# A change to a kernel

A Trainium2 kernel in raw Bass. Each change is traced through the code before it is run; then its result is given, and at the end why.

## The inputs

From the reference program:

~~~python
D_MODEL = 2048
BATCH = 1
SEQ = 256
DEPTH = 2
HEAD_DIM = 128
N_HEADS = D_MODEL // HEAD_DIM
A_Q_HEADS = N_HEADS // 2
A_KV_HEADS = A_Q_HEADS // 4
A_HALF_WINDOW = 128
B_HEADS = N_HEADS - A_Q_HEADS
B_CONFIGS = ((128, 1), (512, 4), (2048, 16))
C_HEADS = N_HEADS
GRID_W = 64
NA_KH = 8
NA_KW = 16
RMS_EPS = 1e-5
NEG = -1e30
A_Q_COLS = A_Q_HEADS * HEAD_DIM
A_KV_COLS = A_KV_HEADS * HEAD_DIM
B_COLS = B_HEADS * HEAD_DIM
AB_WIDTH = A_Q_COLS + B_COLS
AB_SPLITS = (A_Q_COLS,
             A_Q_COLS + A_KV_COLS,
             A_Q_COLS + 2 * A_KV_COLS,
             A_Q_COLS + 2 * A_KV_COLS + B_COLS,
             A_Q_COLS + 2 * A_KV_COLS + 2 * B_COLS,
             A_Q_COLS + 2 * A_KV_COLS + 3 * B_COLS)
AB_IN_COLS = A_Q_COLS + 2 * A_KV_COLS + 3 * B_COLS + AB_WIDTH
C_WIDTH = C_HEADS * HEAD_DIM
C_IN_COLS = 4 * C_WIDTH
DEPTH_2 = 1
POOL_WINDOWS = (2, 4, 8, 16)
POOL_GROUPS = 4
POOL_GROUP_DIM = D_MODEL // 16
GDN_HEAD_DIM = 128
GDN_CONV = 4
def setup_inputs(seed=0):
    out = dict(first_inputs(seed))
    for name, value in second_inputs(seed + 1).items():
        if name != "x":
            out[name + "_2"] = value
    return out
def setup_inputs(seed=0):
    import zlib
    import numpy as np
    out = dict(_drawn_inputs(seed))
    spreads = {}
    factors = {'ln_ab': 7.675,
     'sink_a': 4.877,
     'ln_c': 8.0,
     'rpb_c': 4.262,
     'norm1_w_2': 3.823,
     'pool_b_2': 64.0,
     'gdn_norm_w_2': 23.605,
     'lru_conv_b_2': 10.573,
     'lru_ba_2': 200.0,
     'lru_bx_2': 198.16,
     'norm2_w_2': 12.386,
     'final_norm_w_2': 22.687,
     'pool_scale_2': 7.782}
    for name, (base, spread) in spreads.items():
        noise = np.random.default_rng([zlib.crc32(name.encode()), seed]).standard_normal(out[name].shape)
        drawn = base * np.exp(spread * noise) if base else spread * noise
        out[name] = __import__('jax').numpy.asarray(drawn.astype(out[name].dtype))
    for name, factor in factors.items():
        out[name] = (out[name] * factor).astype(out[name].dtype)
    return out
~~~

## The kernel

This version passes the check below. Parts that the changes do not touch are left out, as marked.

~~~python
from contextlib import ExitStack
import concourse.bass as bass
from concourse import mybir
F32, FR = mybir.dt.float32, mybir.dt.float32r
ALU, ACT, AX_X = mybir.AluOpType, mybir.ActivationFunctionType, mybir.AxisListType.X
P = 128
S = 256
D = 2048
NT = S // P
NK = D // P
PANEL = 512
QK = 4
# ... lines 13 to 68 left out
def program(nc, a):
    ctx = ExitStack()
    with ctx:
# ... lines 72 to 82 left out
        ident = sb("ident", [P, P])
# ... lines 84 to 97 left out
        acc = ctx.enter_context(nc.psum_tensor("acc", [P, 2, 2 * PANEL], F32))
        aux = ctx.enter_context(nc.psum_tensor("aux", [P, 4, PANEL], F32))
# ... lines 100 to 144 left out
        x_back_mm, x_back, x_even = sem("x_back_mm"), sem("x_back"), sem("x_even")
# ... lines 146 to 150 left out
            sem(n) for n in ("gw_high", "gw_low", "gates_out", "gates_turned"))
        ff_conv, ff_gelu, ff_scaled, ff_val, ff_split, final_landed = (
            sem(n) for n in ("ff_conv", "ff_gelu", "ff_scaled", "ff_val", "ff_split", "final_landed"))
        T = lambda b: work[:, 2 * b:2 * b + 2, :]
        E = lambda b: work[:, 4 + 2 * b:6 + 2 * b, :]
        PT = lambda b: work[:, 8 + 2 * b:10 + 2 * b, :]
        AB_K = lambda n: 16 + n // 4 if n < 8 else n + 12 if n < 12 else n + 16
        AB_V = lambda n: 18 + n // 4 if n < 8 else n + 16 if n < 12 else n + 20
        key_tile = lambda layer, n: n + 16 if layer else AB_K(n)
        value_tile = lambda layer, n: n + 32 if layer else AB_V(n)
        needs = lambda layer, n: AT_C + 3 * (n // 4) + 3 if layer else AB_NEEDS[n // 4]
        Vn = lambda b: work[:, 20 + b, :].rearrange("p (k d) -> p k d", k=NT)
        bias = lambda b: work[:, 22 + 2 * b:24 + 2 * b, :]
        cmask = work[:, 26:28, :]
        flat_work, flat_aux = work[:].rearrange("p a s -> p (a s)"), aux[:].rearrange("p a s -> p (a s)")
        def windows(flat, tile):
            at, skip = (tile * S, 0) if tile == 0 else (tile * S - 192, 192)
            return flat[:, at:at + 2 * (S + KEYS_AT)].rearrange("p (t s) -> p t s", t=NT)[:, :, skip:skip + KEYS]
        window = lambda t: slice(t * KEYS_AT, t * KEYS_AT + KEYS)
        keys_of = lambda layer, t: window(t) if layer else slice(0, S)
        by_column = lambda v: v.rearrange("p (r c) -> p c r", r=GRID_H)
        in_columns = lambda v: v.rearrange("p (c r) -> p c r", r=GRID_H)
        from_columns = lambda v: v.rearrange("p a (c r) -> p a r c", r=GRID_H)
        in_rows = lambda v: v.rearrange("p a (r c) -> p a r c", r=GRID_H)
        ss, var, std, rstd = small[:, 0:2], small[:, 2:4], small[:, 4:6], small[:, 6:8]
        parts = gates[:, 156:164].rearrange("p (t i) -> p t i", t=NT)
        parts_f = gates[:, 164:172].rearrange("p (t i) -> p t i", t=NT)
        ss_f, two_var, two_std, two_rstd = small[:, 20:22], small[:, 8:12], small[:, 12:16], small[:, 16:20]
        mx = lambda b: small[:, 8 + 8 * b:10 + 8 * b]
        nm = lambda b: small[:, 10 + 8 * b:12 + 8 * b]
        rs = lambda b: small[:, 12 + 8 * b:14 + 8 * b]
        es = lambda b: small[:, 14 + 8 * b:16 + 8 * b]
        den = lambda b: small[:, 24 + 4 * b:26 + 4 * b]
        rden = lambda b: small[:, 26 + 4 * b:28 + 4 * b]
        xt = proj[:, 48:64, :]
        lnf = proj[:, 48:56, :].rearrange("p a s -> p (a s)")
        final_gain = work[:, 16:24, :].rearrange("p a s -> p (a s)")
        by_token = lambda v: v.rearrange("p (t a) s -> p t (a s)", t=NT)
        x_f = by_token(proj[:, 0:16, :])
        late = lambda m: ff_x[:, 4 * m:4 * m + 4, :, :].rearrange("p k a s -> p k (a s)")
        LAST = slice((N_OUT - 1) * PANEL, N_OUT * PANEL)
        LEFT, PIECES = slice(0, 768), (slice(768, 1408), slice(1408, D))
        scaled_tokens = lambda n: token_scale[:].unsqueeze(1).broadcast_to([P, n, S])
        wide = lambda v: v.rearrange("p k n -> p (k n)").rearrange("p (k n) -> p k n", n=S)
        flipped = lambda p, by_token: sum(p > v for v in by_token) % 2
        ahead = lambda p, by_token: sum(p > v for v in by_token)
        by_head = lambda bank, t: acc[:, bank, t * PANEL:(t + 1) * PANEL].rearrange("p (a d) -> p a d", a=4)
        turned_v = lambda layer, n: layer == 0 and n == 0
        token_v = lambda layer, n: proj[:, value_tile(layer, n), :].rearrange("p (k d) -> p k d", k=NT)
        halves = lambda h: acc[:, h, :].rearrange("p (j a s) -> p j a s", j=2, a=2)
        tiles = lambda first, n: proj[:, first:first + n, :]
        blocks = lambda first, n: proj[:, first:first + n // 2, :].rearrange("p a (b s) -> p (a b) s", b=2)
        wblocks = lambda first, n: work[:, first:first + n // 2, :].rearrange("p a (b s) -> p (a b) s", b=2)
        consts = wblocks(20, 16)
        const = lambda i: consts[:, i, :]
        lru_w = wblocks(6, 12)
        counts = work[:, 12:16, :]
        pool_a, pool_b = work[:, 16:20, :], work[:, 0:3, :]
        gate_w = small[:, 64:256]
        flat_proj = proj[:].rearrange("p a s -> p (a s)")
        first_gain = flat_proj[:, 48 * S - NK:48 * S]
        gw_hi, gw_lo = ff_hi[:, 0, 0:192], ff_hi[:, 1, 0:192]
        gates_t = work[0:12, 5, :]
        inv_norm = lambda x: small[:, 8 + 8 * x:16 + 8 * x]
        eps = small[:, 62:63]
        by_head_tile = lambda v: v.rearrange("p (h t) -> p t h", t=NT)
        inv_q, inv_k = small[:, 8:20], by_head_tile(small[:, 20:32])
        go_norm, inv_q2 = small[:, 64:76], small[:, 76:88]
        decay_rows = lambda h: wblocks(26 + h % 2, 2)
        a_log, dt_bias, exp_a_log, c_neg, c_pos = (small[:, 32 + 6 * i:38 + 6 * i] for i in range(5))
        by_tile = lambda v: v.rearrange("p (t h) -> p t h", t=NT)
        g_x, g_u, g_w, g_eq, g_q, g_rc = (gates[:, 18 * i:18 * i + 18] for i in range(6))
        g_log, g_beta, g_cum, g_ncum = (by_tile(gates[:, 108 + 12 * i:120 + 12 * i]) for i in range(4))
        g_rest, g_nbeta = gates[:, 18:24], by_tile(gates[:, 36:48])
        g_beta1, g_beta2 = by_tile(gates[:, 54:66]), by_tile(gates[:, 66:78])
        bV = blocks(SPARE0, 12)
        gB, gX, gXT = blocks(Q0, 12), blocks(K0, 12), blocks(V0, 12)
        gU = blocks(CONV0 + 12, 12)
        gBm, gW1 = blocks(CONV0, 12), blocks(GR0, 12)
        gram = lambda h: wblocks(2 * h, 4)
# ... lines 231 to 237 stand in the diff
        odd = lambda v, r: blocks_of(v, r)[:, :, :, 1, :]
        packed = lambda v, r: v.rearrange("p m (n b) -> p m n b", b=2 << r)
        x_bank = lambda g: acc_bank(0) if g == 0 else aux[:, 3, :]
        v_bank = lambda g: acc_bank((1, 0, 2)[g])
        def row_of(vector, n):
            return bass.AP(tensor=vector.tensor, offset=0, ap=[[0, P], [1, n]])
        block = ctx.enter_context(nc.Block())
        def paired(eng, n, body, straight=1):
            for i in range(straight):
                body(i, i % 2)
            pairs = (n - straight) // 2
            if pairs:
                with eng.Fori(0, pairs) as r:
                    body(2 * r + straight, straight % 2)
                    body(2 * r + (straight + 1), straight % 2 ^ 1)
            if n % 2 == 0:
                body(n - 1, 1)
        @block.sync
        def _(sp):
            def load(gp, dst, src, chunks=range(4)):
                for c in chunks:
                    sp.wait_ge(lo_ready, 4 * gp - 3 + c)
                    sp.dma_start(dst(c), src(c)).then_inc(raw_landed[c], 16)
            def up_piece(w, col):
                return lambda c: w[c % 2 * (D // 2):(c % 2 + 1) * (D // 2), bass.ds(col + c // 2 * S, S)
                                   ].rearrange("(k p) n -> p k n", p=P)
            def load_up(gp, w, col):
                load(gp, lambda c: wide(raw[:, c]), up_piece(w, col))
            def load_down(gp, w, col, row0=0, chunks=range(4)):
                load(gp, lambda c: raw[:, c], lambda c: w[bass.ds(row0 + c * 512, 512), bass.ds(col, PANEL)
                                                         ].rearrange("(k p) n -> p k n", p=P), chunks)
            def outs(w, gp0):
                with sp.Fori(0, N_OUT) as q:
                    load_down(q + gp0, w, q * PANEL)
            x_rows = a["x"].rearrange("(t p) d -> p t d", p=P)
            def load_x(i):
                cols = slice(i * PANEL, (i + 1) * PANEL)
                sp.dma_start(resid[:, :, cols], x_rows[:, :, cols]).then_inc(x_landed[i], 16)
            def load_middle():
                for out, src in (
                        (work[:, 20:26, :], a["mid_consts"]),
                        (consts[:, M_POOLW:M_POOLW + POOL_G, :], a["pool_w_2"].rearrange("g c d -> c g d")),
                        (lru_w[:, 0:LRU_B, :], a["lru_wa_2"].rearrange("g c d -> c g d")),
                        (lru_w[:, LRU_B:2 * LRU_B, :], a["lru_wx_2"].rearrange("g c d -> c g d")),
                        (counts, a["counts"])):
                    sp.dma_start(out, src).then_inc(mid_landed, 16)
            def load_small():
                for out, src in (
                        (gate_w.rearrange("p (k n) -> p k n", k=NK),
                         a["w_in_2"][:, IN2_GATES:IN2_GATES + 12].rearrange("(k p) n -> p k n", p=P)),
                        (a_log, row_of(a["gdn_a_log_2"], GDN_H)),
                        (dt_bias, row_of(a["gdn_dt_bias_2"], GDN_H))):
                    sp.dma_start(out, src).then_inc(mid_landed, 16)
            def load_first(c, k0, n, landed):
                row = c * 512 + k0 * P
                sp.dma_start(raw[:, c, k0:k0 + n, :],
                             a["w_in_ab"][row:row + n * P, AB_PANELS[0][0]:AB_PANELS[0][0] + PANEL
                                          ].rearrange("(k p) n -> p k n", p=P)).then_inc(landed, 16)
            def load_xt(i):
                sp.dma_start(xt[:, 4 * i:4 * i + 4, :],
                             a["xt"][i * PANEL:(i + 1) * PANEL, :].rearrange("(k p) s -> p k s", p=P)
                             ).then_inc(xt_landed[i], 16)
            for k in range(QK):
                load_first(0, k, 1, piece_landed[k] if k < QK - 1 else raw_landed[0])
            for i in range(1, 3):
                load_xt(i)
                load_first(i, 0, 2, piece_landed[i + 2])
                load_first(i, 2, 2, raw_landed[i])
            load_xt(3)
            load_first(3, 0, QK, raw_landed[3])
            sp.dma_start(ident[:], a["ident"]).then_inc(ident_landed, 16)
            first_up = lambda chunks: load(1, lambda c: wide(raw[:, c]), up_piece(a["w_in_ab"], AB_PANELS[1][0]), chunks)
            first_up((0,))
            load_x(0)
            load_x(1)
            first_up((1,))
            load_x(2)
            load_x(3)
            for i in range(3):
                rows = a[f"rows{i}"]
# ... lines 318 to 366 left out
        def _(act):
# ... lines 368 to 593 left out
            def middle():
                f = nc.scalar.activation
                bank4 = lambda v: v.rearrange("p (a b) -> p a b", a=4)
# ... lines 597 to 602 left out
                def turned_inverse(g):
                    act.wait_ge(x_turned, g + 1)
                    copy(gXT[:, 4 * g:4 * g + 4, :], bank4(x_bank(g))).then_inc(x_copied, 1)
# ... lines 606 to 612 left out
                def first_product(r, g):
                    act.wait_ge(w1_ready, 3 * r + g + 1)
                    copy(gW1[:, 4 * g:4 * g + 4, :], bank4(aux[:, g, :])).then_inc(w1_out, 1)
                def packed_product(r, g):
                    act.wait_ge(w1_ready, 3 * r + g + 1)
                    copy(gW1[upper, 4 * g:4 * g + 4, upper], bank4(aux[upper, g, 0:2 * P])).then_inc(w1_out, 1)
                def even_columns(r, g):
                    act.wait_ge(x_next, 3 * r + g - 2)
                    copy(packed(gBm[:, 4 * g:4 * g + 4, lower], r), even(gXT[:, 4 * g:4 * g + 4, :], r)).then_inc(x_even, 1)
# ... lines 622 to 639 left out
                for g in range(3):
                    act.wait_ge(w1_ready, 3 * 5 + g + 1)
                    copy(gW1[upper, 4 * g:4 * g + 4, lower], bank4(aux[:, g, :])[upper, :, lower]).then_inc(w1_out, 1)
# ... lines 643 to 788 left out
        def _(dve):
# ... lines 790 to 850 left out
            def diagonal(k, scale):
                if k > 0:
                    dve.wait_ge(scale_mm, k)
                tt(scale_diag[:], ident[:].unsqueeze(1).broadcast_to([P, NT, P]),
# ... lines 855 to 964 left out
            def low(layer, j):
                dve.wait_ge(y_hi, 4 * layer + j + 1)
                four = slice(4 * j, 4 * j + 4)
                out, y, hi = ff_lo[:, four, :], proj[:, four, :], ff_hi[:, four, :].bitcast(F32)
# ... lines 969 to 1090 left out
                            ins = stt(gB[:, 2 * h + t, :], cum(t), -1.0, const(M_NAT), ALU.mult, ALU.add)
                    ins.then_inc(decay_arg, 1)
                if 6 <= p < 9 and c == 1:
                    if p == 6:
                        dve.wait_ge(pool_mm, 1)
                    else:
                        dve.wait_ge(decay_cum, p - 6)
                    for h in (2 * (p - 6), 2 * (p - 6) + 1):
                        for t in range(NT):
                            ins = ts(decay_rows(h)[:, t, :], const(M_LE), g_log[:, t, h:h + 1], None, ALU.mult)
                    ins.then_inc(decay_in, 1)
                if 6 <= p < 9 and c == 3:
                    x = p - 6
                    dve.wait_ge(ss_ready, x + 1)
                    ts(inv_norm(x), aux[:, 1, 8 * x:8 * x + 8], 1e-6, None, ALU.add).then_inc(ss_eps, 1)
                if p >= 7 and c == 1:
                    x = p - 7
                    dve.wait_ge(ss_root, x + 1)
                    chain.link(nc.vector.reciprocal(inv_norm(x), inv_norm(x)))
                    if x == 1:
                        chain.link(ts(inv_q, inv_q, SCALE, None, ALU.mult))
                        chain.link(tt(inv_q2, inv_q, inv_q, ALU.mult))
                        chain.link(ts(inv_q2, inv_q2, 1.0 / P, None, ALU.mult))
                    if x == 2:
                        chain.link(tt(g_beta1, g_beta, inv_k, ALU.mult))
                        chain.link(tt(g_beta2, g_beta1, inv_k, ALU.mult))
                        ts(g_nbeta, g_beta2, -1.0, None, ALU.mult).then_inc(beta_ready, 1)
                if 20 <= at < 38 and at != 23:
                    conv_qkv(at - 20)
                if at == 22:
                    conv_qkv(3)
            def middle():
                four = lambda v, g: v[:, 4 * g:4 * g + 4, :]
                bank4 = lambda v: v.rearrange("p (a b) -> p a b", a=4)
                def masked_gram(h):
                    dve.wait_ge(gram_ready, h + 1)
                    dots = aux[:, 2 + h % 2, :].rearrange("p (a b) -> p a b", a=4)
                    chain.link(tt(gram(h)[:, 3, :], dots[:, 3, :], gram(h)[:, 1, :], ALU.mult))
                    tt(gram(h)[:, 0:3, :], dots[:, 0:3, :], gram(h)[:, 0:3, :], ALU.mult)
                    for t in range(NT):
                        ins = stt(gB[:, 2 * h + t, :], aux[:, h % 2, S + t * P:S + (t + 1) * P],
                                  g_beta2[:, t, h:h + 1], gB[:, 2 * h + t, :], ALU.mult, ALU.mult)
                    ins.then_inc(gram_masked, 1)
                def mask(g, level, done):
                    tt(four(gBm, g), four(gB, g), const(level).unsqueeze(1).broadcast_to([P, 4, P]), ALU.mult
                       ).then_inc(done, 1)
                def first_inverse(g):
                    dve.wait_ge(level_first, g + 1)
                    tt(four(gX, g), ident[:].unsqueeze(1).broadcast_to([P, 4, P]), four(gBm, g), ALU.subtract
                       ).then_inc(x_init, 1)
                dve.wait_ge(decay_exp, 3)
                for h in range(4):
                    masked_gram(h)
                first_inverse(0)
                masked_gram(4)
                masked_gram(5)
                first_inverse(1)
                dve.wait_ge(gram_masked, GDN_H)
                mask(2, M_LEVEL, level_first)
                dve.wait_ge(x_init, 2)
                mask(1, M_LEVEL + 1, by_vector)
                first_inverse(2)
                dve.wait_ge(x_init, 3)
                mask(2, M_LEVEL + 1, by_vector)
                dve.wait_ge(w_used, 4 * AT_OUT2)
                to_tile(4 * IN2_PANELS[N_IN2 - 1], 1, LOW_IN2 + N_IN2 - 1)
                split(AT_OUT2, 1)
                def better(r, last=False, amid=None):
                    for g in range(3):
                        dve.wait_ge(z_ready_inv, 3 * r + g + 1)
                        if r == 0:
                            tt(four(gXT, g), four(gXT, g), bank4(aux[:, g, :]), ALU.subtract).then_inc(x_next, 1)
                        else:
                            cols = odd(four(gXT, g), r)
                            tt(cols, cols, packed(bank4(aux[:, g, :])[:, :, upper], r), ALU.subtract).then_inc(x_next, 1)
                    if amid:
                        amid()
                    for g in range(3):
                        dve.wait_ge(x_back_mm, 3 * r + g + 1)
                        if last:
# ... lines 1171 to 1177 stand in the diff
                dve.wait_ge(mid_hi, 1)
                better(0, amid=lambda: low_of(tiles(U0, POOL_G), 0, POOL_G))
                better(1, amid=lambda: low_of(tiles(XR0, LRU_B), POOL_G + GDN_H, LRU_B))
                for r in range(2, 4):
                    better(r)
                better(4, last=True)
                for g in range(3):
                    dve.wait_ge(z_ready_inv, 3 * 5 + g + 1)
                    corner = gXT[upper, 4 * g:4 * g + 4, lower]
                    tt(corner, corner, bank4(aux[:, g, :])[upper, :, lower], ALU.subtract).then_inc(x_next, 1)
                heads = lambda v, t: v[:, t * GDN_H:(t + 1) * GDN_H, :]
                six = lambda v: v[:, 0:GDN_H * P].rearrange("p (a b) -> p a b", a=GDN_H)
                dve.wait_ge(u_mm, 1)
                nc.vector.tensor_copy(heads(gU, 0), six(u_bank)).then_inc(u_out, 1)
                dve.wait_ge(carry_mm, 1)
                for h in range(GDN_H):
                    ins = stt(bV[:, 2 * h + 1, :], six(carry_bank)[:, h, :], g_nbeta[:, 1, h:h + 1], bV[:, 2 * h + 1, :],
                              ALU.mult, ALU.add)
                ins.then_inc(rhs_ready, 1)
                dve.wait_ge(u_mm, 2)
                nc.vector.tensor_copy(heads(gU, 1), six(u_bank)).then_inc(u_out, 1)
                split(AT_OUT2, 2)
                y = lambda j: tiles(K0 + 2 * j, 2)
                for j in range(3):
                    dve.wait_ge(go_sq, j + 1)
                    ins = nc.vector.tensor_reduce(go_norm[:, 4 * j:4 * j + 4], bank4(tiles(SQ0 + 2 * j, 2).rearrange(
                        "p a s -> p (a s)")), AX_X, ALU.add)
                chain.link(ins)
                tt(go_norm, go_norm, inv_q2, ALU.mult).then_inc(go_eps, 1)
                dve.wait_ge(go_root, 1)
                chain.link(nc.vector.reciprocal(go_norm, go_norm))
                chain.link(tt(go_norm, go_norm, inv_q, ALU.mult))
                for j in range(3):
                    tt(four(gW1, j), bank4(aux[:, j, :]),
                       go_norm[:, 4 * j:4 * j + 4].unsqueeze(2).broadcast_to([P, 4, P]), ALU.mult).then_inc(go_scaled, 1)
                def low_part(j):
                    dve.wait_ge(mid_hi, j + 2)
                    hi = act_hi[:, POOL_G + 2 * j:POOL_G + 2 * j + 2, :].bitcast(F32)
                    tt(act_lo[:, POOL_G + 2 * j:POOL_G + 2 * j + 2, :], y(j), hi, ALU.subtract).then_inc(gdn_split, 1)
                dve.wait_ge(silu_done, 6)
                for j in range(3):
                    dve.wait_ge(go_turned, j + 1)
                    stt(y(j), norm_bank(j).rearrange("p (a s) -> p a s", a=2), params[:, PR_GN:PR_GN + 1],
                        tiles(Z0 + 2 * j, 2), ALU.mult, ALU.mult).then_inc(go_y, 1)
                    if j > 0:
                        low_part(j - 1)
                low_part(2)
            def ffn():
                def gate_out(n, i, h):
                    out = work[:, bass.ds(4 * i + 2 * h, 2), :]
                    dve.wait_ge(low_copied, 2 * n + (h + 1))
                    tt(out, halves(h)[:, :, 0, :], out, ALU.add).then_inc(summed, 1)
                    dve.wait_ge(summed, 2 * n + (h + 1))
                    tt(out, out, scaled_tokens(2), ALU.mult).then_inc(evacuated, 1)
                def conv_gate(gp, g, base, i):
                    dve.wait_ge(evacuated, 2 * (gp + i) + 2)
                    chain.n = base + 8 * g + 2 * i
                    conv_rows([ff_gate[:, 4 * i + j, :] for j in range(4)], [work[:, 4 * i + j, :] for j in range(4)],
                              [lambda tap, j=j: params[:, bass.ds(PR_FFN_CONV + 48 * tap + 16 * g + 4 * i + j, 1)]
                               for j in range(4)], [None] * 4, 3).then_inc(ff_conv, 1)
                def scaled_gate(g, i):
                    def between(c):
                        if c == 0:
                            dve.wait_ge(ff_gelu, 4 * g + i + 1)
                            gate = ff_gate[:, bass.ds(4 * i, 4), :]
                            tt(gate, gate, scaled_tokens(4), ALU.mult).then_inc(ff_scaled, 1)
                    return between
                def val_out(g, n, i, h):
                    if h == 0:
                        dve.wait_ge(ff_scaled, 4 * g + i + 1)
                    gate = ff_gate[:, bass.ds(4 * i + 2 * h, 2), :]
                    val = squared[:, h, :].rearrange("p (j s) -> p j s", j=2)
                    dve.wait_ge(low_copied, 2 * n + (h + 1))
                    tt(val, halves(h)[:, :, 0, :], val, ALU.add).then_inc(summed, 1)
                    dve.wait_ge(summed, 2 * n + (h + 1))
                    tt(gate, gate, val, ALU.mult).then_inc(evacuated, 1)
                base = chain.n
                def gate_panel(g, i, first=False):
                    gp = g * N_FFN + AT_FFN
                    n = 8 * g + (i + LOW_FFN)
# ... lines 1258 to 1348 left out
            def scales_by_column(c):
                if c == 2:
                    rows = token_scale[:].rearrange("p (t n) -> p t n", t=NT)
                    chain.link(tt(scale_diag[:], rows, ident[:].unsqueeze(1).broadcast_to([P, NT, P]), ALU.mult))
# ... lines 1353 to 1396 left out
        def _(pool):
# ... lines 1398 to 1425 left out
            def level(g, mask):
                return tt(gBm[:, 4 * g:4 * g + 4, :], gB[:, 4 * g:4 * g + 4, :],
# ... lines 1428 to 1435 left out
            for r in range(1, 5):
                for g in range(3):
                    pool.wait_ge(w1_ready, 3 * r + g - 2)
                    four = lambda v: v[:, 4 * g:4 * g + 4, :]
                    tt(packed(four(gBm)[:, :, upper], r), even(four(gB), r),
                       even(consts[:, M_LEVEL + 1 + r:M_LEVEL + 2 + r, :].broadcast_to([P, 4, P]), r), mul
                       ).then_inc(level_masked, 1)
            for g in range(3):
                pool.wait_ge(w1_ready, 3 * 4 + g + 1)
                tt(gBm[:, 4 * g:4 * g + 4, upper], gB[:, 4 * g:4 * g + 4, upper],
                   const(M_LEVEL + 6)[:, upper].unsqueeze(1).broadcast_to([P, 4, P // 2]), mul).then_inc(level_masked, 1)
# ... lines 1447 to 1455 left out
        def _(pe):
# ... lines 1457 to 1533 left out
            def out_part(c, part):
                gp = AT_OUT2
                x = lambda v, k, t: v[:, 4 * OUT2_ORDER[c] + k, t * P:(t + 1) * P]
                out = lambda t: acc[:, 0, t * PANEL:(t + 1) * PANEL]
                if part == 0:
                    pe.wait_ge(mid_split, c + 1)
                    pe.wait_ge(hi_ready, 4 * gp + c + 1)
                if part == 4:
                    pe.wait_ge(lo_ready, 4 * gp + c + 1)
                if part < 4:
                    for t in range(NT):
                        mm(out(t), x(act_hi, part, t), w_hi[:, c, part, :], start=(c == 0 and part == 0), stop=False)
                        mm(out(t), x(act_lo, part, t), w_hi[:, c, part, :], start=False, stop=False)
                else:
                    for k in (2 * part - 8, 2 * part - 7):
                        for t in range(NT):
                            ins = mm(out(t), x(act_hi, k, t), w_lo[:, c, k, :], start=False, stop=False)
                if part == 5:
                    ins.then_inc(w_used, 1)
# ... lines 1553 to 1590 left out
            def turn(k, i, rows):
                if i >= 2:
                    pe.wait_ge(lo_act, 4 * k + i - 1)
                for j in range(4):
                    for t in range(NT):
                        ins = nc.tensor.transpose(aux[:, 2 * (i % 2) + j // 2, (j % 2) * S + t * P:(j % 2) * S + (t + 1) * P],
                                                  rows[:, t, (4 * i + j) * P:(4 * i + j + 1) * P], ident[:])
# ... lines 1598 to 1617 left out
            def turn_params():
# ... lines 1619 to 1621 left out
                for i in range(3):
                    n = a[f"rows{i}"].shape[0]
                    nc.tensor.transpose(aux[:, 2, at:at + n], work[0:n, i, 0:P], ident[0:n, 0:n]
# ... lines 1625 to 1641 left out
            def turn_v_and_scores(layer, n, b):
# ... lines 1643 to 1646 left out
                if turned_v(layer, n):
                    for at in range(2 * NT):
                        v = proj[:, AB_V(4 * (at // NT)), :]
                        ins = nc.tensor.transpose(aux[:, 2, at * P:(at + 1) * P],
                                                  v[:, at % NT * P:(at % NT + 1) * P], ident[:])
# ... lines 1652 to 1659 left out
            def turn_probs(layer, n, b):
# ... lines 1661 to 1664 left out
                for t in range(NT):
                    for k in range(NT):
                        ins = nc.tensor.transpose(aux[:, 3, k * S + t * P:k * S + (t + 1) * P],
                                                  E(b)[:, t, k * P:(k + 1) * P], ident[:])
# ... lines 1669 to 1728 left out
            def mixers(p, c):
# ... lines 1730 to 1737 left out
                if (p, c) == (1, 0):
                    pe.wait_ge(gates_out, 1)
                    for t in range(NT):
                        ins = nc.tensor.transpose(aux[:, 0, S + 12 * t:S + 12 * t + 12],
                                                  gates_t[:, t * P:(t + 1) * P], ident[0:12, 0:12])
# ... lines 1743 to 1771 left out
                        pe.wait_ge(ss_eps, x)
                    for i in range(8):
                        ins = mm(aux[:, 1, 8 * x + i:8 * x + i + 1], work[:, 12 + i // 2, (i % 2) * P:(i % 2 + 1) * P],
                                 const(M_ONES)[:, 0:1], start=True, stop=True)
                    ins.then_inc(ss_ready, 1)
                if 6 <= p < 9 and c == 3:
                    pe.wait_ge(decay_in, p - 5)
                    if p == 6:
                        pe.wait_ge(gates_ready, 1)
                    else:
                        pe.wait_ge(decay_exp, p - 6)
                    for i in range(4):
                        ins = mm(aux[:, 0, i * P:(i + 1) * P], const(M_ONES), decay_rows(i // 2)[:, i % 2, :],
                                 start=True, stop=True)
                    ins.then_inc(decay_cum, 1)
            def middle():
                pe.wait_ge(silu_done, 3)
                pe.wait_ge(decay_exp, 3)
                for h in range(GDN_H):
                    q, k = proj[:, CONV0 + h, :], proj[:, CONV0 + 6 + h, :]
                    if h >= 2:
                        pe.wait_ge(gram_masked, h - 1)
                    low, high = aux[:, h % 2, :], aux[:, 2 + h % 2, :]
                    for t in range(NT):
                        kt = k[:, t * P:(t + 1) * P]
                        mm(low[:, S + t * P:S + (t + 1) * P], kt, kt, start=True, stop=True)
                    mm(high[:, 0:S], k[:, 0:P], q, start=True, stop=True)
                    mm(high[:, S:S + P], k[:, P:S], q[:, P:S], start=True, stop=True)
                    mm(high[:, S + P:2 * S], k[:, 0:P], k[:, P:S], start=True, stop=True).then_inc(gram_ready, 1)
                def turn_inverse(g):
                    pe.wait_ge(x_init, g + 1)
                    for i in range(4):
                        ins = nc.tensor.transpose(x_bank(g)[:, i * P:(i + 1) * P], gX[:, 4 * g + i, :], ident[:])
                    ins.then_inc(x_turned, 1)
                def turn_values(g):
                    for m in range(4 * g, 4 * g + 4):
                        ins = nc.tensor.transpose(v_bank(g)[:, (m % 4) * P:(m % 4 + 1) * P],
                                                  proj[:, CONV0 + 12 + m // 2, (m % 2) * P:(m % 2 + 1) * P], ident[:])
                    ins.then_inc(gv_turned, 1)
                def first_product(g):
                    for i in range(4):
                        ins = mm(aux[:, g, i * P:(i + 1) * P], gBm[:, 4 * g + i, :], gXT[:, 4 * g + i, :],
                                 start=True, stop=True)
                    ins.then_inc(w1_ready, 1)
                pe.wait_ge(evacuated, 2 * AT_OUT2 - 1)
                turn_inverse(0)
                pe.wait_ge(silu_done, 4)
                turn_values(0)
                pe.wait_ge(x_copied, 1)
                pe.wait_ge(level_masked, 1)
                pe.wait_ge(gram_masked, GDN_H)
                first_product(0)
                turn_inverse(1)
                turn_values(1)
                pe.wait_ge(x_copied, 2)
                turn_inverse(2)
                pe.wait_ge(by_vector, 1)
                first_product(1)
                pe.wait_ge(x_copied, 3)
                pe.wait_ge(by_vector, 2)
                first_product(2)
                pe.wait_ge(silu_done, 5)
                pe.wait_ge(evacuated, 2 * AT_OUT2)
                turn_values(2)
                def first_better():
                    for g in range(3):
                        pe.wait_ge(w1_out, g + 1)
                        for i in range(4):
                            m = 4 * g + i
                            ins = mm(aux[:, g, i * P:(i + 1) * P], gX[:, m, :], gW1[:, m, :], start=True, stop=True)
                        ins.then_inc(z_ready_inv, 1)
                def better(r):
                    for g in range(3):
                        pe.wait_ge(level_masked, 3 * r + g - 1)
                        pe.wait_ge(x_next, 3 * r + g - 2)
                        for i in range(4):
                            m = 4 * g + i
                            ins = mm(aux[upper, g, i * P // 2:(i + 1) * P // 2], gBm[:, m, upper],
                                     odd(gXT[:, m:m + 1, :], r)[:, 0], start=True, stop=True)
                        ins.then_inc(w1_ready, 1)
# ... lines 1852 to 1859 stand in the diff
                        for i in range(4):
                            m = 4 * g + i
                            ins = mm(aux[:, g, i * P:i * P + P // 2], gX[upper, m, :], gW1[upper, m, upper],
                                     start=True, stop=True)
                        ins.then_inc(z_ready_inv, 1)
                def last_better():
                    for g in range(3):
                        pe.wait_ge(level_masked, 3 * 5 + g - 1)
                        pe.wait_ge(x_next, 3 * 5 + g - 2)
                        for i in range(4):
                            m = 4 * g + i
                            ins = mm(aux[upper, g, i * P + P // 2:(i + 1) * P], gBm[:, m, upper], gXT[:, m, lower],
                                     start=True, stop=True)
                        ins.then_inc(w1_ready, 1)
                        for i in range(4):
                            ins = nc.tensor.transpose(half_bank(g)[upper, i, upper], gXT[upper, 4 * g + i, upper],
                                                      ident[upper, upper])
                        ins.then_inc(x_back_mm, 1)
                    for g in range(3):
                        pe.wait_ge(w1_out, 3 * 5 + g + 1)
                        pe.wait_ge(x_back, 3 * 5 + g - 2)
                        for i in range(4):
                            m = 4 * g + i
                            ins = mm(aux[upper, g, i * P + P // 2:(i + 1) * P], gX[upper, m, upper], gW1[upper, m, lower],
                                     start=True, stop=True)
                        ins.then_inc(z_ready_inv, 1)
                first_better()
                pe.wait_ge(gv_ready, 3)
# ... lines 1888 to 1895 stand in the diff
                ins.then_inc(u_mm, 1)
                out_part(0, 2)
                pe.wait_ge(u_out, 1)
                for h in range(GDN_H):
                    ins = mm(carry_bank[:, h * P:(h + 1) * P], gram(h)[:, 3, :], gU[:, h, :], start=True, stop=True)
                ins.then_inc(carry_mm, 1)
                out_part(0, 3)
                out_part(0, 4)
                pe.wait_ge(rhs_ready, 1)
                for h in range(GDN_H):
                    ins = mm(u_bank[:, h * P:(h + 1) * P], gXT[:, 2 * h + 1, :], bV[:, 2 * h + 1, :],
                             start=True, stop=True)
                ins.then_inc(u_mm, 1)
                out_part(0, 5)
                pe.wait_ge(u_out, 2)
                for h in range(GDN_H):
                    out = lambda t: aux[:, h // 2, (h % 2) * S + t * P:(h % 2) * S + (t + 1) * P]
                    mm(out(0), gram(h)[:, 0, :], gU[:, h, :], start=True, stop=True)
                    mm(out(1), gram(h)[:, 1, :], gU[:, h, :], start=True, stop=False)
                    ins = mm(out(1), gram(h)[:, 2, :], gU[:, GDN_H + h, :], start=False, stop=True)
                    if h % 2 == 1:
                        ins.then_inc(go_ready, 1)
                for part in range(4):
                    out_part(1, part)
                for j in range(3):
                    pe.wait_ge(go_scaled, j + 1)
                    for i in range(4):
                        ins = nc.tensor.transpose(norm_bank(j)[:, i * P:(i + 1) * P], gW1[:, 4 * j + i, :], ident[:])
                    ins.then_inc(go_turned, 1)
                for part in range(4, 6):
                    out_part(1, part)
            pe.wait_ge(ones_ready, 1)
            warm_up(10)
            attention_layer(0)
            deproject(AT_OUT_AB, N_OUT, ff_hi, ff_lo, lambda c: pe.wait_ge(y_lo, c + 1),
                      between=turning(1, AT_OUT_AB))
            attention_layer(1)
            deproject(AT_OUT_C, N_OUT, ff_hi, ff_lo, lambda c: pe.wait_ge(y_lo, 4 + c + 1),
                      between=turning(2, AT_OUT_C))
            panel(AT_IN2, act_x, lambda c: mixers(0, c), **first_of(2, AT_OUT_C))
            for p in range(1, N_IN2):
                panel(AT_IN2 + p, act_x, lambda c: mixers(p, c))
            middle()
            def mixed(c):
                pe.wait_ge(gdn_split, c)
            deproject(AT_OUT2, N_OUT, act_hi, act_lo, mixed, between=turning(3, AT_OUT2), order=OUT2_ORDER, begun=2)
            for g in range(FFN_GROUPS):
                gp = g * N_FFN + AT_FFN
                if g == 0:
                    panel(gp, ff_x, **first_of(3, AT_OUT2))
                else:
                    panel(gp, ff_x, after_out=True)
                for i in range(1, 8):
                    panel(gp + i, ff_x)
                deproject(gp + 8, 4 if g < FFN_GROUPS - 1 else 3, act_hi, act_lo,
                          lambda c: pe.wait_ge(ff_split, 4 * g + c + 1))
            last_panel(AT_FFN + FFN_GROUPS * N_FFN - 1)
def shape_constants():
    import numpy as np
    t = np.arange(S)
    dist = np.abs(t[:, None] - t[None, :]).astype(np.float32)
    slopes = np.exp2(-8.0 * np.arange(1, HEADS + 1, dtype=np.float32) / HEADS).astype(np.float32)
    band = np.where(dist <= 128, 0.0, NEG)
    count = sum(((t[:, None] - t[None, :]) % d == 0) & (dist <= w // 2) for w, d in ((128, 1), (512, 4), (2048, 16)))
    held = np.where(count > 0, np.log(np.maximum(count, 1)), NEG)
    bias = np.stack([-slopes[h] * dist + (band if h < A_HEADS else held) for h in range(HEADS)])
    bias = bias.reshape(HEADS, NT, P, S).transpose(0, 2, 1, 3)
    col = np.arange(GRID_W)
    start = np.clip(col - 8, 0, GRID_W - 16)
    inside = (col[None, :] >= start[:, None]) & (col[None, :] < start[:, None] + 16)
    by_column = np.repeat(np.repeat(np.where(inside, 0.0, NEG), GRID_H, 0), GRID_H, 1)
    cmask = by_column.reshape(NT, P, S).transpose(1, 0, 2)
    q = np.arange(P)
    level = [(q[:, None] // (2 * b) == q[None, :] // (2 * b)) & (q[:, None] % (2 * b) >= b) & (q[None, :] % (2 * b) < b)
             for b in (1, 2, 4, 8, 16, 32, 64)]
    nat = np.where(q[None, :] <= q[:, None], 0.0, NEG)
    mid = [*level, nat, nat.T, q[:, None] <= q[None, :], q[:, None] > q[None, :], np.ones((P, P))]
    counts = np.stack([1.0 / np.minimum(t + 1, w) for w in (2, 4, 8, 16)])
    return {
        "ident": np.eye(P, dtype=np.float32),
# ... lines 1976 to 2016 left out
~~~

## The check

Each version is built for the chip and then run in the instruction-level simulator with its race detector on. The run must end, and the outputs must be finite and agree with the reference within bounds. A version can fail by a data race, a semaphore race, a deadlock, NaN or inf, wrong values, a read of memory that it has not written, or a refusal by the build. The simulator fills memory that was never written with NaN and refuses most reads of bytes that still belong to an earlier tile. The race detector takes semaphore waits and drains, with what follows from them, as order. Queue order serves between TensorE's matmuls and transposes, except in the row-tile case below; on another engine it does not order a compute instruction's write after an earlier compute instruction's read, whatever the distance. It also counts as data races, when nothing orders them, two engines on one PSUM bank and 32-partition quadrant, reads included; two matmuls from different row tiles of one tiling mode into one bank and quadrant; and two Pool instructions in which different Q7 cores both read or both write the same 16 partitions, the cores being counted from each operand's start partition. A wait on an engine's compute instruction covers its earlier compute instructions. Most reads of SBUF or PSUM bytes last written under another tensor's name are refused, padding included.

## Change 1, to the kernel above

~~~diff
--- before.py
+++ after.py
@@ -231,7 +231,8 @@
         u_bank, carry_bank = acc[:, 1, :], aux[:, 0:2, :].rearrange("p b n -> p (b n)")
         norm_bank = lambda j: aux[:, 3, :] if j == 2 else acc[:, 1, j * PANEL:(j + 1) * PANEL]
         acc_bank = lambda i: acc[:, i // 2, (i % 2) * PANEL:(i % 2 + 1) * PANEL]
-        half_bank = lambda g: (aux[:, 3, :] if g == 2 else acc_bank(2 + g)).rearrange("p (a b) -> p a b", a=4)
+        back_bank = lambda g: aux[:, 3, :] if g == 2 else acc_bank(2 + g)
+        half_bank = lambda g: back_bank(g).rearrange("p (a b) -> p a b", a=4)
         upper, lower = slice(0, P // 2), slice(P // 2, P)
         blocks_of = lambda v, r: v.rearrange("p m (n a b) -> p m n a b", a=2, b=2 << r)
         even = lambda v, r: blocks_of(v, r)[:, :, :, 0, :]
@@ -1171,7 +1172,7 @@
                             nc.vector.tensor_copy(gX[upper, 4 * g:4 * g + 4, upper], half_bank(g)[upper, :, upper]
                                                   ).then_inc(x_back, 1)
                         else:
-                            nc.vector.tensor_copy(four(gX, g)[upper], bank4(acc_bank(g))[upper]).then_inc(x_back, 1)
+                            nc.vector.tensor_copy(four(gX, g)[upper], bank4(back_bank(g))[upper]).then_inc(x_back, 1)
                 def low_of(y, first, n):
                     tt(act_lo[:, first:first + n, :], y, act_hi[:, first:first + n, :].bitcast(F32), ALU.subtract
                        ).then_inc(mid_split, 1)
@@ -1852,8 +1853,10 @@
                     for g in range(3):
                         pe.wait_ge(x_even, 3 * r + g - 2)
                         for i in range(4):
-                            ins = nc.tensor.transpose(acc_bank(g)[upper, i * P:(i + 1) * P], gBm[:, 4 * g + i, lower], ident[:])
+                            ins = nc.tensor.transpose(back_bank(g)[upper, i * P:(i + 1) * P], gBm[:, 4 * g + i, lower], ident[:])
                         ins.then_inc(x_back_mm, 1)
+                    if r in (2, 4):
+                        out_part(0, r // 2 - 1)
                     for g in range(3):
                         pe.wait_ge(w1_out, 3 * r + g + 1)
                         pe.wait_ge(x_back, 3 * r + g - 2)
@@ -1888,8 +1891,6 @@
                 for r in range(1, 5):
                     better(r)
                 last_better()
-                out_part(0, 0)
-                out_part(0, 1)
                 pe.wait_ge(x_next, 3 * 6)
                 for h in range(GDN_H):
                     ins = mm(u_bank[:, h * P:(h + 1) * P], gXT[:, 2 * h, :], bV[:, 2 * h, :], start=True, stop=True)
~~~

### Trace

1. The diff, hunk by hunk.
 - Hunk 1 adds `back_bank`: g=0 is `acc_bank(2)`, g=1 is `acc_bank(3)`, g=2 is `aux[:, 3, :]`. `half_bank` keeps its three banks.
 - Hunk 2: the DVE copy into `gX[upper]` reads `back_bank(g)`, not `acc_bank(g)`.
 - Hunk 3: PE transposes of `gBm[..lower]` in `better(r)` write `back_bank(g)[upper]`. `out_part(0, 0)` runs at r=2 and `out_part(0, 1)` at r=4, after the transposes.
 - Hunk 4 removes both calls after `last_better()`.

2. Writer and reader pairing. PE `better(1)` raises `x_back_mm` to 1..3, which DVE `better(0)` awaits (`3 * r + g + 1`). PE r=4 raises it to 10..12, awaited by DVE `better(3)`. `last_better` raises it to 13..15 for DVE r=4 with `last=True`, which reads `half_bank`. Each pair names the same bank.

3. Are the new banks free at r=1? `acc_bank(2)` was written by `turn_values(2)`, and PE passes `gv_ready` 3 before the loop. `acc_bank(3)` belonged to the last panel; `evacuated` 2*AT_OUT2 was awaited. `aux[:, 3]` held `turn_inverse(1)` and `(2)`, copied by ACT; `x_copied` 3 was awaited, as was `gram_masked` GDN_H for the dots. All three are free.

4. Is the reuse between rounds ordered? In r=1 PE waits `x_back` 1, 2, 3 before its second products, so r=2 transposes follow all three DVE reads. At r=4 the waits are 10, 11, 12, so `last_better`, which now shares banks with the previous round, overwrites nothing unread. The K=64 transposes there follow K=128 ones into the same bank, but `x_back` 12 puts the earlier ones complete, so no row-tile overlap remains.

5. Bank conflicts within a round. While DVE reads acc banks 2, 3 or aux 3, PE writes aux 0..2 for z, and `out_part` writes `acc[:, 0, t * PANEL:...]`, which is acc banks 0 and 1. ACT reads aux 0..2 through `w1_out`. PE z into aux g waits `w1_out` 3r+g+1. The banks are disjoint, or the waits cover them.

6. Accumulation. `out_part(0, 0)` at r=2 starts with `start=True` on both t, then adds. The Trainium skill (PSUM) says a `first_mm` clears the written bits of its whole bank on the quadrants written, so any transpose or started matmul in acc banks 0 or 1 before the group ends would spoil it. After r=2, the transposes go to acc 2, 3 and aux 3, z and first products to aux, and u to `acc[:, 1]`, which is banks 2 and 3. None touches banks 0 and 1 until parts 2..5. The old `acc_bank(0)` and `(1)` transposes would have; hunk 3 moved them. The sum survives.

7. Who last read acc banks 0 and 1? `x_bank(0)` was copied under `x_copied`, and `v_bank(0)`, `v_bank(1)` under `gv_ready` 3. Both waits precede r=2.

8. Are the operands ready at r=2? Part 0 waits `mid_split` 1 and `hi_ready` 4*AT_OUT2+1. DVE gives `mid_split` 1 in `better(0)`'s `amid`, before its `x_back` copies 1..3, which PE awaited in r=1. `low_of(tiles(U0, POOL_G), 0, POOL_G)` fills act tiles 0..3. `mid_split` 2 (tiles 10..15) comes in DVE `better(1)` after `x_next` 4..6, and is not sure at r=2. That would matter only if `OUT2_ORDER[0]` were 2 or 3; the constant is left out. The wait `c + 1` pairs the first chunk with the first increment, so the printed lines point to order 0. `out_part(1, ...)` waits 2.

9. Can the earlier wait deadlock? `hi_ready`'s producer is left out. DVE runs `split(AT_OUT2, 1)` before `better(0)`, and chunk 1 counts after chunk 0 on that semaphore, so chunk 0 appears finished before x_next feeds PE r=1. No printed producer needs a PE step after r=2. `mid_hi` 1 is awaited by DVE before `better(0)`, hence also earlier. Nothing closes a cycle.

10. Part 1 at r=4 has no wait and reuses part 0's; the queue keeps sums in order. `w_used` still comes only at part 5, so weight slots are not released early.

11. The removed place. The u matmul still waits `x_next` 18, and `x_back` 13..15 in `last_better` frees acc 2 and 3 for `u_bank`. `bV` rests on `gv_ready` 3. No needed wait left with the block, since the `mid_split` and `hi_ready` waits moved earlier on the same queue.

12. Weighing. The riskiest new access is `out_part(0, 0)` reading `act_lo` at r=2 while acc banks 0 and 1 stay open; `mid_split` 1 and the move to `back_bank` close it. Unseen remain `OUT2_ORDER` and the ACT order for `hi_ready`. The forecast is a pass.

Verdict before the run: it passes the check (chance of passing: 88 in 100).

### Result

The version passed the check. It also gave the right result on a Trainium2 chip.

## Why change 1 passed

A near version failed with a data race:

~~~text
PsumBankConflict: PSUM bank conflict (core 0): DVE READ(acc) and the earlier PE WRITE(acc) both use PSUM bank 0, partitions 0-31, and nothing orders them: the earlier instruction is PE instruction #6152 and engine DVE is only synchronized with PE instructions through #6142.
Prior Instruction I-12946 :  PE Matmult out=[dt.float32@acc_set:[[2048, 128], [1, 512]]] in=[dt.float32r@w_hi_set:[[4096, 128], [1, 512]], dt.float32r@act_x_set+256:[[8192, 128], [1, 128]]] start_tensor_calc=False stop_tensor_calc=False tile_size=(128, 128) tile_position=(0, 0) 
[cut]
~~~

From that version to this one:

~~~diff
--- before.py
+++ after.py
@@ -232,5 +232,6 @@
         norm_bank = lambda j: aux[:, 3, :] if j == 2 else acc[:, 1, j * PANEL:(j + 1) * PANEL]
         acc_bank = lambda i: acc[:, i // 2, (i % 2) * PANEL:(i % 2 + 1) * PANEL]
-        half_bank = lambda g: (aux[:, 3, :] if g == 2 else acc_bank(2 + g)).rearrange("p (a b) -> p a b", a=4)
+        back_bank = lambda g: aux[:, 3, :] if g == 2 else acc_bank(2 + g)
+        half_bank = lambda g: back_bank(g).rearrange("p (a b) -> p a b", a=4)
         upper, lower = slice(0, P // 2), slice(P // 2, P)
         blocks_of = lambda v, r: v.rearrange("p m (n a b) -> p m n a b", a=2, b=2 << r)
@@ -1172,5 +1173,5 @@
                                                   ).then_inc(x_back, 1)
                         else:
-                            nc.vector.tensor_copy(four(gX, g)[upper], bank4(acc_bank(g))[upper]).then_inc(x_back, 1)
+                            nc.vector.tensor_copy(four(gX, g)[upper], bank4(back_bank(g))[upper]).then_inc(x_back, 1)
                 def low_of(y, first, n):
                     tt(act_lo[:, first:first + n, :], y, act_hi[:, first:first + n, :].bitcast(F32), ALU.subtract
@@ -1853,5 +1854,5 @@
                         pe.wait_ge(x_even, 3 * r + g - 2)
                         for i in range(4):
-                            ins = nc.tensor.transpose(acc_bank(g)[upper, i * P:(i + 1) * P], gBm[:, 4 * g + i, lower], ident[:])
+                            ins = nc.tensor.transpose(back_bank(g)[upper, i * P:(i + 1) * P], gBm[:, 4 * g + i, lower], ident[:])
                         ins.then_inc(x_back_mm, 1)
                     if r in (2, 4):
~~~

The change starts the output accumulation group early: `out_part(0, 0)` at r=2 and `out_part(0, 1)` at r=4 write `acc[:, 0, t * PANEL:(t + 1) * PANEL]`, PSUM banks 0 and 1, and the group stays open until later parts. The easiest break is another user of those banks. In this version the transposes and the DVE copy both go through `back_bank(g)`, which is `acc_bank(2)`, `acc_bank(3)` and `aux[:, 3, :]`, so nothing in the printed rounds touches banks 0 and 1 after r=2 but the group itself. Reuse of the new banks is held by `pe.wait_ge(x_back, 3 * r + g - 2)`.

The near version kept `acc_bank(g)` in both lines. Its message names a PE Matmult of `w_hi` with `act_x` tiles into PSUM bank 0 and a DVE read of `acc` there, with DVE synchronized only through PE #6142 and the matmul at #6152. That read is `bank4(acc_bank(g))[upper]` for g=0: from the last g=0 transpose, eight more transposes and the first two matmuls of `out_part` make the ten instructions from #6142 to #6152. `x_back_mm` fires before `out_part`, so its wait does not cover the later matmul. The deciding rule is the checker's, shown by the message: two engines on one bank and quadrant need order. The PSUM page says the same pairing raises an error on the chip. The near version on a chip: not run.

The trace in hindsight. Steps 5 and 6 decided it: the copy reads acc banks 2, 3 or aux 3 while `out_part` writes banks 0 and 1, and the old transposes there would have spoiled the open sum. Step 5 did not name the DVE read of bank 0 as the race that the old line would give. Step 4 holds: the wait on `x_back` 12 stands after the transposes of r=4 and before `last_better`, so the K=128 transposes are complete before the K=64 ones start. Steps 8 and 9 rested on left-out lines, `OUT2_ORDER` and the producer of `hi_ready`. The pass settles both for the simulator, and the right chip result agrees.

To carry over. When an accumulating matmul group is moved into a loop, list every other read and write of its banks until the group ends, TensorE's own transposes and started matmuls included, and check that each is complete before the group's first matmul, or that it uses other banks.
